# Rescheduling the differential mixer's post-normalisation, its transposes, the value copies and the first output-projection add

A Trainium2 kernel in raw Bass, reviewed for correctness before it was run.

## The reference

~~~python
import math
import jax, jax.numpy as jnp
from jax import lax
import numpy as np
D_MODEL = 2048
BATCH = 1
SEQ = 256
DEPTH = 2
CHUNK = 64
HEAD_DIM = 64
ROPE_THETA = 10000.0
EPS = 1e-6
NEG_INF = -1e30
A_HEADS = 8
A_BACK = 8
REL_CLIP = 128
A_WIDTH = A_HEADS * HEAD_DIM
B_HEADS = 16
B_KV_HEADS = 2
B_GROUP = B_HEADS // B_KV_HEADS
WINDOW = 128
B_BACK = WINDOW // CHUNK - 1
B_WIDTH = B_HEADS * HEAD_DIM
B_KV_WIDTH = B_KV_HEADS * HEAD_DIM
C_HEADS = 4
C_DIM = HEAD_DIM
C_VDIM = 2 * HEAD_DIM
C_WIDTH = C_HEADS * C_VDIM
Q_BLOCK = 128
MIX_WIDTH = A_WIDTH + B_WIDTH + C_WIDTH
IN_COLS = [A_WIDTH, A_WIDTH, A_WIDTH, B_WIDTH, B_KV_WIDTH, B_KV_WIDTH, C_WIDTH, C_WIDTH, C_WIDTH]
IN_WIDTH = sum(IN_COLS)
D_FF = 4 * D_MODEL
kernel_name = "hybrid_chunk_streaming_encoder"
def rmsnorm(x, g):
    xf = x.astype(jnp.float32)
    y = xf * lax.rsqrt(jnp.mean(xf * xf, axis=-1, keepdims=True) + EPS)
    return (y * g.astype(jnp.float32)).astype(x.dtype)
def rope_tables(seq, dtype):
    inv_freq = 1.0 / (ROPE_THETA ** (jnp.arange(0, HEAD_DIM, 2, dtype=jnp.float32) / HEAD_DIM))
    ang = jnp.arange(seq, dtype=jnp.float32)[:, None] * inv_freq[None, :]
    ang = jnp.concatenate([ang, ang], axis=-1)
    return jnp.cos(ang).astype(dtype), jnp.sin(ang).astype(dtype)
def apply_rope(x, cos, sin):
    shape = (1, x.shape[1]) + (1,) * (x.ndim - 3) + (x.shape[-1],)
    c, s = cos.reshape(shape), sin.reshape(shape)
    half = x.shape[-1] // 2
    rot = jnp.concatenate([-x[..., half:], x[..., :half]], axis=-1)
    return x * c + rot * s
def chunk_band(t, n_back):
    b, s, h, d = t.shape
    nc = s // CHUNK
    tc = t.reshape(b, nc, CHUNK, h, d)
    pad = jnp.pad(tc, ((0, 0), (n_back, 0), (0, 0), (0, 0), (0, 0)))
    return jnp.concatenate([pad[:, j:j + nc] for j in range(n_back + 1)], axis=2)
def band_valid(nc, n_back):
    c = jnp.arange(nc)[:, None]
    j = jnp.arange(n_back + 1)[None, :]
    return jnp.repeat((c - n_back + j) >= 0, CHUNK, axis=1)
def mixer_chunked_relbias(q, k, v, q_g, k_g, rel_bias):
    b, s, h, d = q.shape
    nc = s // CHUNK
    q = rmsnorm(q, q_g)
    k = rmsnorm(k, k_g)
    qc = q.reshape(b, nc, CHUNK, h, d)
    kb = chunk_band(k, A_BACK)
    vb = chunk_band(v, A_BACK)
    scores = jnp.einsum('bnqhd,bnkhd->bnhqk', qc, kb).astype(jnp.float32) * (d ** -0.5)
    band_len = (A_BACK + 1) * CHUNK
    rel = (A_BACK * CHUNK + jnp.arange(CHUNK))[:, None] - jnp.arange(band_len)[None, :]
    idx = jnp.clip(rel, -REL_CLIP, REL_CLIP) + REL_CLIP
    scores = scores + rel_bias.astype(jnp.float32)[:, idx][None, None]
    valid = band_valid(nc, A_BACK)
    scores = jnp.where(valid[None, :, None, None, :], scores, NEG_INF)
    p = jax.nn.softmax(scores, axis=-1)
    out = jnp.einsum('bnhqk,bnkhd->bnqhd', p.astype(v.dtype), vb)
    return out.reshape(b, s, h * d)
def mixer_swa_sinks(q, k, v, q_g, k_g, sinks, cos, sin):
    b, s, h, d = q.shape
    nc = s // CHUNK
    q = apply_rope(rmsnorm(q, q_g), cos, sin)
    k = apply_rope(rmsnorm(k, k_g), cos, sin)
    qc = q.reshape(b, nc, CHUNK, B_KV_HEADS, B_GROUP, d)
    kb = chunk_band(k, B_BACK)
    vb = chunk_band(v, B_BACK)
    scores = jnp.einsum('bnqhgd,bnjhd->bnhgqj', qc, kb).astype(jnp.float32) * (d ** -0.5)
    valid = band_valid(nc, B_BACK)
    scores = jnp.where(valid[None, :, None, None, None, :], scores, NEG_INF)
    sink = jnp.broadcast_to(
        sinks.astype(jnp.float32).reshape(1, 1, B_KV_HEADS, B_GROUP, 1, 1),
        scores.shape[:-1] + (1,))
    p = jax.nn.softmax(jnp.concatenate([scores, sink], axis=-1), axis=-1)[..., :-1]
    out = jnp.einsum('bnhgqj,bnjhd->bnqhgd', p.astype(v.dtype), vb)
    return out.reshape(b, s, h * d)
def mixer_diff(q, k, v, q_g, k_g, lq1, lk1, lq2, lk2, subln_g, lam_init, cos, sin):
    b, s = q.shape[0], q.shape[1]
    q = apply_rope(rmsnorm(q, q_g), cos, sin)
    k = apply_rope(rmsnorm(k, k_g), cos, sin)
    lam = (jnp.exp(jnp.sum(lq1.astype(jnp.float32) * lk1.astype(jnp.float32)))
           - jnp.exp(jnp.sum(lq2.astype(jnp.float32) * lk2.astype(jnp.float32))) + lam_init)
    outs = []
    for i in range(s // Q_BLOCK):
        kend = (i + 1) * Q_BLOCK
        qi = q[:, i * Q_BLOCK:kend]
        ki = k[:, :kend]
        vi = v[:, :kend]
        scores = jnp.einsum('bqhpd,bkhpd->bhpqk', qi, ki).astype(jnp.float32) * (C_DIM ** -0.5)
        q_chunk = (i * Q_BLOCK + jnp.arange(Q_BLOCK)) // CHUNK
        k_chunk = jnp.arange(kend) // CHUNK
        allowed = k_chunk[None, :] <= q_chunk[:, None]
        scores = jnp.where(allowed[None, None, None], scores, NEG_INF)
        p = jax.nn.softmax(scores, axis=-1)
        diff = p[:, :, 0] - lam * p[:, :, 1]
        outs.append(jnp.einsum('bhqk,bkhd->bqhd', diff.astype(v.dtype), vi))
    out = jnp.concatenate(outs, axis=1)
    out = rmsnorm(out, subln_g) * (1.0 - lam_init)
    return out.reshape(b, s, C_WIDTH)
def setup_inputs(seed: int = 0) -> dict:
    key = jax.random.key(seed)
    ks = jax.random.split(key, 20)
    f32 = jnp.float32
    def nrm(k, shape, scale):
        return jax.random.normal(k, shape, f32) * scale
    def gain(k, shape):
        return 1.0 + 0.02 * jax.random.normal(k, shape, f32)
    L = DEPTH
    return {
        "x": jax.random.normal(ks[0], (BATCH, SEQ, D_MODEL), f32),
        "norm1_g": gain(ks[1], (L, D_MODEL)),
        "w_in": nrm(ks[2], (L, D_MODEL, IN_WIDTH), D_MODEL ** -0.5),
        "a_qnorm_g": gain(ks[3], (L, HEAD_DIM)),
        "a_knorm_g": gain(ks[4], (L, HEAD_DIM)),
        "a_rel_bias": nrm(ks[5], (L, A_HEADS, 2 * REL_CLIP + 1), 0.1),
        "b_qnorm_g": gain(ks[6], (L, HEAD_DIM)),
        "b_knorm_g": gain(ks[7], (L, HEAD_DIM)),
        "b_sinks": nrm(ks[8], (L, B_HEADS), 0.5),
        "c_qnorm_g": gain(ks[9], (L, C_DIM)),
        "c_knorm_g": gain(ks[10], (L, C_DIM)),
        "c_lambda_q1": nrm(ks[11], (L, C_DIM), 0.1),
        "c_lambda_k1": nrm(ks[12], (L, C_DIM), 0.1),
        "c_lambda_q2": nrm(ks[13], (L, C_DIM), 0.1),
        "c_lambda_k2": nrm(ks[14], (L, C_DIM), 0.1),
        "c_subln_g": gain(ks[15], (L, C_VDIM)),
        "w_out": nrm(ks[16], (L, MIX_WIDTH, D_MODEL), MIX_WIDTH ** -0.5),
        "norm2_g": gain(ks[17], (L, D_MODEL)),
        "w_up": nrm(ks[18], (L, D_MODEL, D_FF), D_MODEL ** -0.5),
        "w_down": nrm(ks[19], (L, D_FF, D_MODEL), D_FF ** -0.5),
    }
def reference(x, norm1_g, w_in, a_qnorm_g, a_knorm_g, a_rel_bias, b_qnorm_g, b_knorm_g, b_sinks,
              c_qnorm_g, c_knorm_g, c_lambda_q1, c_lambda_k1, c_lambda_q2, c_lambda_k2, c_subln_g,
              w_out, norm2_g, w_up, w_down):
    b, s, _ = x.shape
    cos, sin = rope_tables(s, x.dtype)
    splits = np.cumsum(IN_COLS)[:-1].tolist()
    for l in range(DEPTH):
        h = rmsnorm(x, norm1_g[l])
        proj = h @ w_in[l]
        aq, ak, av, bq, bk, bv, cq, ck, cv = jnp.split(proj, splits, axis=-1)
        out_a = mixer_chunked_relbias(
            aq.reshape(b, s, A_HEADS, HEAD_DIM), ak.reshape(b, s, A_HEADS, HEAD_DIM),
            av.reshape(b, s, A_HEADS, HEAD_DIM), a_qnorm_g[l], a_knorm_g[l], a_rel_bias[l])
        out_b = mixer_swa_sinks(
            bq.reshape(b, s, B_HEADS, HEAD_DIM), bk.reshape(b, s, B_KV_HEADS, HEAD_DIM),
            bv.reshape(b, s, B_KV_HEADS, HEAD_DIM), b_qnorm_g[l], b_knorm_g[l], b_sinks[l], cos, sin)
        lam_init = 0.8 - 0.6 * math.exp(-0.3 * l)
        out_c = mixer_diff(
            cq.reshape(b, s, C_HEADS, 2, C_DIM), ck.reshape(b, s, C_HEADS, 2, C_DIM),
            cv.reshape(b, s, C_HEADS, C_VDIM), c_qnorm_g[l], c_knorm_g[l],
            c_lambda_q1[l], c_lambda_k1[l], c_lambda_q2[l], c_lambda_k2[l], c_subln_g[l],
            lam_init, cos, sin)
        mixed = jnp.concatenate([out_a, out_b, out_c], axis=-1)
        x = x + mixed @ w_out[l]
        h2 = rmsnorm(x, norm2_g[l])
        x = x + jnp.square(jax.nn.relu(h2 @ w_up[l])) @ w_down[l]
    return x
_drawn_inputs = setup_inputs
def setup_inputs(seed=0):
    import zlib
    import numpy as np
    out = dict(_drawn_inputs(seed))
    spreads = {}
    factors = {'norm1_g': 3.223,
     'a_qnorm_g': 8.0,
     'a_knorm_g': 8.0,
     'a_rel_bias': 6.883,
     'b_qnorm_g': 8.0,
     'b_knorm_g': 8.0,
     'b_sinks': 8.0,
     'c_qnorm_g': 5.85,
     'c_knorm_g': 5.398,
     'c_lambda_q1': 4.092,
     'c_lambda_q2': 3.028,
     'c_lambda_k2': 2.67,
     'c_subln_g': 6.217}
    for name, (base, spread) in spreads.items():
        noise = np.random.default_rng([zlib.crc32(name.encode()), seed]).standard_normal(out[name].shape)
        drawn = base * np.exp(spread * noise) if base else spread * noise
        out[name] = __import__('jax').numpy.asarray(drawn.astype(out[name].dtype))
    for name, factor in factors.items():
        out[name] = (out[name] * factor).astype(out[name].dtype)
    return out
~~~

## The kernel before

This version passed the check below.

Parts that the change does not touch are left out, as marked.

~~~python
from contextlib import ExitStack
import concourse.bass as bass
import numpy as np
from concourse import mybir
F32 = mybir.dt.float32
F32R = mybir.dt.float32r
I32 = mybir.dt.int32
ALU = mybir.AluOpType
ACT = mybir.ActivationFunctionType
AX_X = mybir.AxisListType.X
P = 128
D = 2048
SEQ = 256
DEPTH = 2
CHUNK = 64
HD = 64
EPS = 1e-6
MASKED = -8e30
RT = SEQ // P
KT = D // P
IN_W = 4352
D_FF = 4 * D
CW = 512
REL = 128
RB = 2 * REL + 1
EXT = 384
PROJ = [("Cq", 2816, 512), ("Ck", 3328, 512), ("Cv", 3840, 512), ("Bkv", 2560, 256), ("Bq0", 1536, 512),
        ("Bq1", 2048, 512), ("Aq", 0, 512), ("Ak", 512, 512), ("Av", 1024, 512)]
NPROJ = len(PROJ)
UPC = 8
QK = [0, 1, 3, 4, 5, 6, 7]
ROPED = [0, 1, 3, 4, 5]
PU = NPROJ * UPC
PAIRS_CB, PAIRS_A = [6, 7, 2, 3, 4, 5], [0, 1]
OUT = ([(c, k) for c in (0, 1) for k in PAIRS_CB] + [(c, k) for k in PAIRS_A for c in (0, 1)]
       + [(c, k) for c in (2, 3) for k in PAIRS_CB + PAIRS_A])
OUT_LAST = {c: PU + max(i for i, u in enumerate(OUT) if u[0] == c) for c in range(4)}
UP0 = PU + len(OUT)
LOOP0 = UP0 + 32
LOOPS, LOOP_UNITS = 3, 64
DOWN3 = LOOP0 + LOOPS * LOOP_UNITS
UNITS = DOWN3 + 32
AHEAD = 4
RAWS = 8
FIRST_LOADS = 4
CHUNKS = NPROJ + 4 + 48
EVICTIONS = [(CHUNKS - 1) // 2, CHUNKS // 2]
LOOP_EVICTIONS = 6
POOL_UNITS = list(range(58, 88, 3))
VECTOR_SPLITS = UNITS - len(POOL_UNITS)
JOBS = 32
C_SCORES = [24, 26, 31, 33, 35, 37, 39, 41]
SCORES = {**{s: j for j, s in enumerate(C_SCORES)}, **{49 + j: 8 + j for j in range(16)}, **{69 + j: 24 + j for j in range(8)}}
EXPS = {s + 1: j for s, j in SCORES.items()}
COMBINE = {32: 0, 35: 1, 39: 2, 43: 3}
FILLS = 28
PROBS_T = {**{s: h for h, s in enumerate((33, 37, 41, 45))}, **{51 + j: 4 + j for j in range(16)}, **{71 + j: 20 + j for j in range(8)}}
VALUES = {s + 2: f for s, f in PROBS_T.items()}
POST_C = 48
QUARTERS = {**{57 + 4 * q: q for q in range(4)}, 77: 4, 81: 5}
QUARTER_SLOT = [2, 0, 1, 2, 0, 1]
T_USE = {**{n + 2: ("x1", 5 + n) for n in range(3)}, 13: ("qk", 0, 0), 14: ("qk", 0, 1), 22: ("qk", 1, 0), 23: ("qk", 1, 1),
         38: ("qk", 3, 0), 45: ("qk", 4, 0), 46: ("qk", 4, 1), 52: ("mixC", 6), 55: ("mixC", 7), 53: ("qk", 5, 0),
         54: ("qk", 5, 1), 58: ("mix", 2), 59: ("qk", 6, 0), 60: ("qk", 6, 1), 62: ("mix", 3), 66: ("mix", 4),
         67: ("qk", 7, 0), 68: ("qk", 7, 1), 70: ("mix", 5), 79: ("mix", 0), 82: ("mix", 1)}
for _c in range(4):
    for _n in range(2):
        T_USE[OUT_LAST[_c] + 2 + _n + (1 if _c == 1 else 0)] = ("x2", 2 * _c + _n)
for _c in range(2):
    for _n in range(2):
        T_USE[DOWN3 + 16 + 4 * _c + 3 + 2 + _n] = ("x1", 2 * _c + _n)
T_USE[DOWN3 + 16 + 8 + 3 + 2] = ("x1", 4)
T_STEPS = sorted(T_USE)
T_NUMBER = {s: n for n, s in enumerate(T_STEPS)}
T_USES = len(T_STEPS)
T_BEFORE = 6
PANEL_STEPS = [s for s in T_STEPS if T_USE[s][0] != "qk"]
PANEL_NUMBER = {s: n for n, s in enumerate(PANEL_STEPS)}
PANELS = len(PANEL_STEPS)
PANELS_BEFORE = 5
PANEL_OF_MIX = {T_USE[s][1]: n for n, s in enumerate(PANEL_STEPS) if T_USE[s][0] in ("mix", "mixC")}
FIRST_X2 = min(n for n, s in enumerate(PANEL_STEPS) if T_USE[s][0] == "x2")
MIX_SOURCES = {6: 0, 7: 0, 2: 1, 3: 2, 4: 3, 5: 4, 0: 5, 1: 6}
NORM_STEP = {0: 13, 1: 22, 3: 38, 4: 45, 5: 53, 6: 58, 7: 66}
NORM_AT = {s: c for c, s in NORM_STEP.items()}
STATS_AT = {8 * c + 7 + 1: c for c in QK}
TURNS_AT = {**{8 * c + 7 + 2 + n: (c, [n]) for c in ROPED for n in range(3)}, **{8 * c + 7 + 2: (c, [0, 1, 2]) for c in (6, 7)}}
HEADS_AT = (5, 7, 8)
EXPS_X1, EXPS_X2 = 0, {OUT_LAST[c] + 1: c for c in range(4)}
EXPS_X1_LATE = {DOWN3 + 16 + 4 * c + 4: c for c in range(3)}
G1, G1_NEXT, G2, A_GAIN, SUBLN, NLAM, SINK, NSINK, ONE, PARS = 0, 16, 32, 48, 49, 50, 51, 67, 83, 84
R_G1, R_G2, R_AQ, R_AK, R_SUB, ROWS = 0, 32, 64, 66, 68, 70
C_ID, C_MASK, C_MASKB, C_COS, C_SIN, CONSTS = 0, 128, 384, 640, 704, 768
BIG = 3.0e38
def lam_init(layer):
    return 0.8 - 0.6 * float(np.exp(-0.3 * layer))
def vector_splits(n):
    return n - sum(u < n for u in POOL_UNITS)
def before(n, parity):
    return (n - 1) // 2 if parity == 0 else n // 2
def encoder(nc, x_in, norm1_g, w_in, a_qnorm_g, a_knorm_g, a_rel_bias, b_qnorm_g, b_knorm_g, b_sinks, c_qnorm_g,
            c_knorm_g, c_lambda_q1, c_lambda_k1, c_lambda_q2, c_lambda_k2, c_subln_g, w_out, norm2_g, w_up, w_down,
            consts, out):
    with ExitStack() as ctx:
        def sb(name, shape, dt=F32):
            return ctx.enter_context(nc.sbuf_tensor(name, shape, dt))
        def sem(name):
            return ctx.enter_context(nc.semaphore(name))
# ... lines 109 to 111 left out
        raw_ring = sb("raw_ring", [P, RAWS, 2, CW])
        w_hi = sb("w_hi", [P, AHEAD, 2, CW], F32R)
        w_lo = sb("w_lo", [P, AHEAD, 2, CW], F32R)
        head_in = sb("head_in", [P, RT * CW])
        head_sq = sb("head_sq", [P, RT * CW])
# ... lines 117 to 141 left out
        acc = ctx.enter_context(nc.psum_tensor("acc", [P, 4, CW], F32))
        ps_s = ctx.enter_context(nc.psum_tensor("ps_s", [P, CW], F32))
        ps_p = ctx.enter_context(nc.psum_tensor("ps_p", [P, CW], F32))
        ps_v = ctx.enter_context(nc.psum_tensor("ps_v", [P, CW], F32))
        ps_t = ctx.enter_context(nc.psum_tensor("ps_t", [P, CW], F32))
        ext_dram = nc.dram_tensor("ext_bias", (DEPTH, 8, EXT), F32, kind="Internal").ap()
        ident = const[:, C_ID:C_ID + P]
        start_banks = [acc[:, n, :] for n in range(4)] + [ps_t[:, :]]
        def banks(n):
            return [acc[:, 2 * (n % 2) + r, :] for r in range(RT)] if n else [ps_s[:, :], ps_p[:, :]]
        raw_loaded = [sem(f"raw_loaded{i}") for i in range(RAWS)]
        hi_ready = sem("hi_ready")
        split_done = sem("split_done")
        pool_split = sem("pool_split")
        unit_done = sem("unit_done")
        evicted = [sem("evicted0"), sem("evicted1")]
        first_out = sem("first_out")
        summed = sem("summed")
# ... lines 160 to 190 left out
        H_CHUNKS = 16
        class Place:
            def __init__(self, l, i=None):
                self.l, self.i = l, i
            def at(self, per_layer, n, per_turn=0):
                v = self.l * per_layer + n
                return v if self.i is None else v + self.i * per_turn
            def unit(self, u):
                return self.at(UNITS, u, LOOP_UNITS)
            def evictions(self, chunk):
                p = chunk % 2
                return self.at(EVICTIONS[p], before(chunk, p) + 1, LOOP_EVICTIONS)
# ... lines 203 to 248 left out
        def _(sp):
            def load(pl, u, w, width, offset, cols):
                at = sp.snap(offset)
                if u - RAWS in POOL_UNITS:
                    sp.wait_ge(pool_split, pl.at(len(POOL_UNITS), POOL_UNITS.index(u - RAWS) + 1))
                else:
                    sp.wait_ge(split_done, pl.at(VECTOR_SPLITS, vector_splits(u - RAWS + 1) + RAWS, LOOP_UNITS))
# ... lines 256 to 320 left out
            for c in range(4):
                n = CHUNKS - 4 + c
                sp.wait_ge(evicted[n % 2], Place(DEPTH - 1).evictions(n) + 1)
                sp.dma_start(out[0, :, c * CW:(c + 1) * CW].rearrange("(r p) n -> p r n", p=P),
                             x[:, :, c * CW:(c + 1) * CW]).then_inc(stored, 16)
            sp.wait_ge(stored, 16 * 4)
        @block.tensor
        def _(pe):
# ... lines 329 to 332 left out
            def unit_is_split(pl, u):
                if u in POOL_UNITS:
                    pe.wait_ge(pool_split, pl.at(len(POOL_UNITS), POOL_UNITS.index(u) + 1))
                else:
                    pe.wait_ge(split_done, pl.at(VECTOR_SPLITS, vector_splits(u + 1) + RAWS, LOOP_UNITS))
            def rows_unit(pl, u, src, kts, chunk, first, last, cols):
                slot, p, bank = u % AHEAD, chunk % 2, banks(chunk)
                if first and chunk:
                    pe.wait_ge(evicted[p], pl.evictions(chunk))
                if first and not chunk:
                    pe.wait_ge(maxed, pl.at(JOBS, 1))
                    pe.wait_ge(pt_copied, pl.at(FILLS, 1))
                unit_is_split(pl, u)
                for j, kt in enumerate(kts):
                    for r in range(RT):
                        mm = three_passes(bank[r][:, 0:cols], src[0][:, kt, r * P:(r + 1) * P],
                                          src[1][:, kt, r * P:(r + 1) * P], w_hi[:, slot, j, 0:cols],
                                          w_lo[:, slot, j, 0:cols], first and j == 0, last and j == 1)
                mm.then_inc(unit_done, 1)
            def up_unit(pl, u, k, chunk):
                slot, p = u % AHEAD, chunk % 2
                if k == 0:
                    pe.wait_ge(evicted[p], pl.evictions(chunk))
                unit_is_split(pl, u)
                for j in range(2):
                    for f in range(4):
# ... lines 359 to 364 left out
                        mm = pe.matmul(o, lo, xt[0][:, kt, :], start=False, stop=last, skip_group_check=True)
                mm.then_inc(unit_done, 1)
            def transposes(blocks, bank=ps_t):
                for n, b in enumerate(blocks):
# ... lines 369 to 372 left out
            def use_t(pl, s):
                use = T_USE[s]
                if use[0] == "qk":
                    c = use[1]
                    pe.wait_ge(normed, pl.at(len(QK), QK.index(c) + 1))
                    if c == 3:
                        blocks = [head_sq[:, r * SEQ + g * P:r * SEQ + (g + 1) * P] for g in range(2) for r in range(RT)]
# ... lines 380 to 389 left out
                else:
                    c = use[1] // 2
                    n = NPROJ + c if use[0] == "x2" else CHUNKS - 4 + c
                    if use[0] == "x1" and c >= 2 and s < PU:
                        pe.wait_ge(evicted[n % 2], pl.at(EVICTIONS[n % 2], 1))
                    else:
                        pe.wait_ge(evicted[n % 2], Place(pl.l).evictions(n) + 1)
                    blocks = x_panel(use[1])
                pe.wait_ge(t_free, pl.at(T_USES, T_BEFORE + T_NUMBER[s]))
# ... lines 399 to 419 left out
            def transpose_probs(pl, f):
# ... lines 421 to 428 left out
                mm.then_inc(pt_ready, 1)
            def values(pl, f):
                if f < 4:
                    v, dv, chunk = [v_ca[:, t, f * P:(f + 1) * P] for t in range(RT)], P, 2
# ... lines 433 to 435 left out
                else:
                    v, dv, chunk = [v_ca[:, t, (f - 20) * HD:(f - 19) * HD] for t in range(RT)], HD, 8
                pe.wait_ge(evicted[chunk % 2], pl.evictions(chunk) + 1)
                pe.wait_ge(pt_copied, pl.at(FILLS, f + 2))
                pe.wait_ge(pv_copied, pl.at(FILLS, f + 1))
# ... lines 441 to 461 left out
            def mlp(pl, s, part, buf, c, k, n):
# ... lines 463 to 466 left out
                else:
                    if k == 0 and c % 4 == 0:
                        done = (4 if s >= DOWN3 else 0) + 2 * (buf + 1) + (8 if s >= DOWN3 else 0)
                        pe.wait_ge(h_done, pl.at(H_CHUNKS, done, 4))
                    rows_unit(pl, s, ht, (8 * buf + 2 * k, 8 * buf + 2 * k + 1), n, k == 0, k == 3, CW)
                if s in T_USE:
                    use_t(pl, s)
            pe.sem_inc(unit_done, AHEAD)
            pe.wait_ge(ident_loaded, 16)
            pe.wait_ge(g1_loaded, 16)
# ... lines 477 to 487 left out
        def _(act):
            def split_hi(pl, u, cols=CW):
                act.wait_ge(raw_loaded[u % RAWS], pl.at(16 * UNITS // RAWS, 16 * (u // RAWS + 1), 16 * LOOP_UNITS // RAWS))
                act.wait_ge(unit_done, pl.unit(u + 1))
                act.copy(w_hi[:, u % AHEAD, :, 0:cols], raw_ring[:, u % RAWS, :, 0:cols]).then_inc(hi_ready, 1)
            def hi_of_panel(pl, s, n=None):
                if n is None:
# ... lines 495 to 503 left out
            def square_x(pl, which, c, count, waits):
                for s, v in waits:
                    act.wait_ge(s, v)
                for r in range(RT):
                    if count is not None or r:
                        act.wait_ge(x_squared, r if count is None else count + r)
                    act.activation(junk, x[:, r, c * CW:(c + 1) * CW], ACT.Square,
                                   accum_out=x_sums[:, which, r, c:c + 1]).then_inc(x_squared, 1)
            def evict_proj(pl, c):
                name, _, cols = PROJ[c]
                p, bank = c % 2, banks(c)
                act.wait_ge(unit_done, pl.unit(8 * c + 8 + AHEAD))
                if c == 0:
                    act.wait_ge(ext_stored, 16)
                    act.wait_ge(rstd_ready, pl.at(2, 1))
                for r in range(RT):
# ... lines 520 to 524 left out
                    else:
                        dst = v_ca[:, r, :] if name in ("Cv", "Av") else head_in[:, r * CW:(r + 1) * CW]
                        src = bank[r]
                        if name not in ("Cv", "Av"):
                            act.activation(head_sq[:, r * CW:(r + 1) * CW], src, ACT.Square, scale=scale)
                    last = act.activation(dst, src, ACT.Copy, scale=scale)
                last.then_inc(evicted[p] if c else first_out, 1)
            def copy_qk(pl, s):
                _, c, r = T_USE[s]
# ... lines 534 to 537 left out
                dst = qk_t[{0: 0, 1: 1, 4: 2, 5: 1, 6: 0, 7: 1}[c]][:, :, r * P:(r + 1) * P]
                src = ps_t[:, :].rearrange("p (b q) -> p b q", b=4)
                if c == 7:
                    act.activation(dst, src, ACT.Copy, scale=cur[:, A_GAIN:A_GAIN + 1]).then_inc(t_free, 1)
                else:
                    act.copy(dst, src).then_inc(t_free, 1)
            def exponentials(pl, j):
                act.wait_ge(maxed, pl.at(JOBS, j + 2))
                s = probs[:, j % 3, :]
                act.activation(s[:, 0:P], s[:, 0:P], ACT.Exp, bias=neg_max[:, j, 0:1], scale=-1.0,
                               accum_out=sums[:, j, 0:1])
                last = act.activation(s[:, P:3 * P], s[:, P:3 * P], ACT.Exp, bias=neg_max[:, j, 1:2], scale=-1.0,
                                      accum_out=sums[:, j, 1:2])
                if 8 <= j < 24:
                    h = j - 8
                    last = act.activation(sink_e[:, h, :], neg_max[:, j, :], ACT.Exp, bias=cur[:, SINK + h:SINK + h + 1])
                last.then_inc(exped, 1)
            def copy_values(pl, f):
                act.wait_ge(pv_ready, pl.at(FILLS, f + 1))
                if f < 4:
                    dst = mixed[:, 0:2, f * P:(f + 1) * P]
                    src = ps_v[:, 0:2 * P].rearrange("p (r d) -> p r d", r=RT)
                else:
                    q = (f - 4) // 4
                    dst = mixed[:, QUARTER_SLOT[q], :].rearrange("p (r h d) -> p r h d", r=RT, h=4)[:, :, f % 4, :]
                    src = ps_v[:, 0:P].rearrange("p (r d) -> p r d", r=RT)
                act.copy(dst, src).then_inc(pv_copied, 1)
            def mix(pl, s):
                u = s + AHEAD
                if s - 1 in PANEL_NUMBER:
                    hi_of_panel(pl, s - 1)
                if s in EXPS:
                    exponentials(pl, EXPS[s])
                split_hi(pl, u, PROJ[u // UPC][2] if u < PU else CW)
                if s == EXPS_X1:
                    square_x(pl, 0, 3, pl.at(16, 6), [(evicted[0], pl.at(EVICTIONS[0], 1))])
                if s in EXPS_X2:
                    c = EXPS_X2[s]
                    square_x(pl, 1, c, pl.at(16, 8 + 2 * c), [(evicted[(NPROJ + c) % 2], pl.evictions(NPROJ + c) + 1)])
                if s < PU and s % UPC == UPC - 1:
                    evict_proj(pl, s // UPC)
                if s in VALUES:
                    copy_values(pl, VALUES[s])
                if s in T_USE and T_USE[s][0] == "qk":
                    copy_qk(pl, s)
            def activations(pl, s, part, c, k, n):
                if part == "up" and k == UPC - 1:
                    act.wait_ge(unit_done, pl.unit(s + 1 + AHEAD))
                    act.activation(mlp_t[c % 2][:, :], acc[:, 2 * (n % 2):2 * (n % 2) + 2, :].rearrange("p b n -> p (b n)"),
                                   ACT.Relu).then_inc(evicted[n % 2], 1)
                late = late_chunk(s, part, c, k, 1)
                if late is not None:
                    q, count = late
                    act.wait_ge(relu2, pl.at(H_CHUNKS, count + 1, 4))
                    act.copy(ht[0][:, 4 * q:4 * q + 4, :].rearrange("p k n -> p (k n)"), mlp_t[q % 2][:, :]).then_inc(h_hi, 1)
            def mlp(pl, s, part, buf, c, k, n):
                if s - 1 in PANEL_NUMBER:
                    hi_of_panel(pl, s - 1)
                split_hi(pl, s + AHEAD)
                activations(pl, s, part, c, k, n)
                if s in EXPS_X2:
                    cc = EXPS_X2[s]
                    square_x(pl, 1, cc, pl.at(16, 8 + 2 * cc), [(evicted[(NPROJ + cc) % 2], pl.evictions(NPROJ + cc) + 1)])
                if s in EXPS_X1_LATE:
                    cc = EXPS_X1_LATE[s]
                    m = CHUNKS - 4 + cc
                    square_x(pl, 0, cc, pl.at(16, 16 + 2 * cc), [(evicted[m % 2], pl.evictions(m) + 1)])
            act.dma_start(const[:, C_ID:C_ID + P], consts[:, C_ID:C_ID + P]).then_inc(ident_loaded, 16)
            for g, row in ((a_qnorm_g, R_AQ), (a_knorm_g, R_AK)):
                act.dma_start(rows[row:row + DEPTH, :].rearrange("l (t d) -> l t d", t=2),
                              bass.AP(g.tensor, 0, [[HD, DEPTH], [0, 2], [1, HD]])).then_inc(rows_loaded, 16)
            act.dma_start(rows[R_SUB:R_SUB + DEPTH, :], c_subln_g).then_inc(rows_loaded, 16)
            act.dma_start(head_sq[0:DEPTH * 8, 0:RB], a_rel_bias.rearrange("l h n -> (l h) n")).then_inc(rel_loaded, 16)
            for n, g in enumerate((c_lambda_q1, c_lambda_k1, c_lambda_q2, c_lambda_k2)):
                act.dma_start(head_in[:, n * P:(n + 1) * P], bass.AP(g.tensor, 0, [[0, P], [1, P]])).then_inc(lam_loaded, 16)
            act.sem_inc(pv_copied, 1)
            start = Place(0)
            for n in range(PANELS_BEFORE):
                hi_of_panel(start, None, n)
                if n < AHEAD:
                    split_hi(start, n)
                if 0 < n < 4:
# ... lines 620 to 628 left out
        def _(dve):
# ... lines 630 to 634 left out
            def split_lo(pl, u, cols=CW):
                dve.wait_ge(hi_ready, pl.unit(u + 1))
                dve.tensor_tensor(w_lo[:, u % AHEAD, :, 0:cols], raw_ring[:, u % RAWS, :, 0:cols],
                                  w_hi[:, u % AHEAD, :, 0:cols].bitcast(F32), ALU.subtract).then_inc(split_done, 1)
            def rsqrt(dst, sq, n, scale):
                rsqrt_guess(sq, n, scale)
                for turn in range(3):
                    rsqrt_turn(dst, n, turn)
            def rsqrt_guess(sq, n, scale, at=(0, 1, 2)):
                v, a, y = (small[:, i, 0:n] for i in at)
                link(dve.tensor_scalar(v, sq, scale, EPS, ALU.mult, ALU.add))
                link(dve.tensor_scalar(a.bitcast(I32), v.bitcast(I32), 1, None, ALU.logical_shift_right))
                link(dve.tensor_scalar(y.bitcast(I32), a.bitcast(I32), -1.0, float(0x5F3759DF), ALU.mult, ALU.add))
            def rsqrt_turn(dst, n, turn, at=(0, 1, 2)):
                v, a, y = (small[:, i, 0:n] for i in at)
                link(dve.tensor_tensor(a, y, y, ALU.mult))
                link(dve.scalar_tensor_tensor(a, a, -0.5, v, ALU.mult, ALU.mult))
                link(dve.scalar_tensor_tensor(y if turn < 2 else dst, a, 1.5, y, ALU.add, ALU.mult))
            def panel_v(pl, s, n=None):
                if n is None:
# ... lines 655 to 658 left out
                    kind, k, g = use[0], use[1], cur
                    col = {"x1": G1 if s < PU else G1_NEXT, "x2": G2}.get(kind)
                    if col is not None:
                        gain = g[:, col + 2 * k:col + 2 * k + 2]
                    else:
                        col = SUBLN if kind == "mixC" else ONE
                        gain = bcast(g[:, col:col + 1], [P, 2])
                    dve.wait_ge(panel_done, pl.at(PANELS, PANELS_BEFORE + PANEL_NUMBER[s] - 1))
# ... lines 667 to 686 left out
            def row_norm(pl, which):
                dve.wait_ge(x_squared, pl.at(16, 8 if which == 0 else 16))
                tot = small[:, 3, 0:RT]
                link(dve.tensor_reduce(tot, x_sums[:, which, :, :], AX_X, ALU.add))
                if which == 0:
                    rsqrt(small[:, 4, 0:RT], tot, RT, 1.0 / D)
# ... lines 693 to 696 left out
            def head_sums(pl, c):
                n = 4 if c == 3 else 16
                if c:
                    dve.wait_ge(evicted[c % 2], pl.evictions(c) + 1)
                else:
                    dve.wait_ge(first_out, pl.l + 1)
                dve.tensor_reduce(small[:, 5, 0:n], head_sq[:, 0:n * HD].rearrange("p (g d) -> p g d", d=HD), AX_X,
                                  ALU.add).then_inc(summed, 1)
                dve.wait_ge(summed, pl.at(len(QK), QK.index(c) + 1))
                rsqrt_guess(small[:, 5, 0:n], n, 1.0 / HD, HEADS_AT)
            def head_turns(pl, c, turns):
                for turn in turns:
                    rsqrt_turn(small[:, 4, 0:4 if c == 3 else 16], 4 if c == 3 else 16, turn, HEADS_AT)
            def head_norm(pl, c):
                if c in ROPED:
                    dve.wait_ge(roped, pl.at(len(ROPED), ROPED.index(c) + 1))
                if c == 3:
                    for r in range(RT):
# ... lines 715 to 722 left out
            def mask_and_max(pl, j):
# ... lines 724 to 727 left out
                for r, (lo, n) in enumerate(((0, P), (P, SEQ))):
                    if j < 24:
                        col = C_MASK if j < 8 or r == 0 else C_MASKB
                        add = const[:, col + SEQ - n:col + SEQ]
                    else:
                        add = bass.AP(bias_t[:, :, :].tensor, (j - 24) * SEQ + n - 1, [[8 * SEQ, P], [-1, n]])
                    first = BIG if not 8 <= j < 24 else cur[:, NSINK + j - 8:NSINK + j - 7]
                    last = dve.tensor_tensor_reduce(probs[:, j % 3, lo:lo + n], ps_s[:, lo:lo + n], add, -0.125, first,
                                                    ALU.add, ALU.min, neg_max[:, j, r:r + 1])
                last.then_inc(maxed, 1)
            def combine(pl, h):
                j = 2 * h
                dve.wait_ge(exped, pl.at(JOBS, j + 2))
                f = small[:, 6, 0:4].rearrange("p (m r) -> p m r", m=2)
                link(dve.reciprocal(f, sums[:, j:j + 2, :]))
                link(dve.tensor_scalar(small[:, 6, 2:4], small[:, 6, 2:4], cur[:, NLAM:NLAM + 1], None, ALU.mult))
                a, b = probs[:, j % 3, :], probs[:, (j + 1) % 3, :]
                parts = ((0, P), (P, 3 * P))
                dve.tensor_scalar(b[:, 0:P], b[:, 0:P], small[:, 6, 2:3], None, ALU.mult)
                link(dve.tensor_scalar(b[:, P:3 * P], b[:, P:3 * P], small[:, 6, 3:4], None, ALU.mult))
                for r, (lo, hi) in enumerate(parts):
                    last = dve.scalar_tensor_tensor(a[:, lo:hi], a[:, lo:hi], small[:, 6, r:r + 1], b[:, lo:hi], ALU.mult, ALU.add)
                last.then_inc(combined, 1)
            def copy_probs(pl, f):
                dve.wait_ge(pt_ready, pl.at(FILLS, f + 1))
                dve.tensor_copy(probs_t[:, f % 2, :], ps_p[:, 0:3 * P]).then_inc(pt_copied, 1)
            def post_c(pl, part):
                if part == 0:
                    dve.wait_ge(pv_copied, pl.at(FILLS, 5))
                    for r in range(RT):
                        for h in range(4):
                            v = mixed[:, r, h * P:(h + 1) * P]
                            last = dve.tensor_tensor_reduce(
                                probs[:, :, :].rearrange("p s n -> p (s n)")[:, (4 * r + h) * P:(4 * r + h + 1) * P], v, v, 1.0, 0.0,
                                ALU.mult, ALU.add, small[:, 6, r * 4 + h:r * 4 + h + 1])
                    link(last)
                    rsqrt_guess(small[:, 6, 0:8], 8, 1.0 / P)
                else:
                    rsqrt_turn(small[:, 3, 0:8], 8, part - 1)
                if part == 3:
                    v = mixed[:, 0:2, :].rearrange("p r (h d) -> p (r h) d", h=4)
                    dve.tensor_tensor(v, v, small[:, 3, 0:8].unsqueeze(2).to_broadcast([P, 8, P]), ALU.mult).then_inc(mix_ready, 1)
            def quarter(pl, q):
                f = 4 + 4 * q
                dve.wait_ge(pv_copied, pl.at(FILLS, f + 5))
                j = f + 4
                den = sums[:, j:j + 4, :]
                if q < 4:
                    link(dve.tensor_tensor(den, den, sink_e[:, 4 * q:4 * q + 4, :], ALU.add))
                link(dve.reciprocal(small[:, 3, 0:8].rearrange("p (r h) -> p h r", r=RT), den))
                v = mixed[:, QUARTER_SLOT[q], :].rearrange("p (g d) -> p g d", d=HD)
                dve.tensor_tensor(v, v, small[:, 3, 0:8].unsqueeze(2).to_broadcast([P, 8, HD]), ALU.mult).then_inc(mix_ready, 1)
            def mix(pl, s):
                u = s + AHEAD
                if s - 1 in PANEL_NUMBER:
                    panel_lo(pl, s - 1)
                if s in COMBINE:
                    combine(pl, COMBINE[s])
                if POST_C <= s < POST_C + 4:
                    post_c(pl, s - POST_C)
                if s in STATS_AT:
                    head_sums(pl, STATS_AT[s])
                if s in NORM_AT:
                    head_norm(pl, NORM_AT[s])
                if s in QUARTERS:
                    quarter(pl, QUARTERS[s])
                if u not in POOL_UNITS:
                    split_lo(pl, u, PROJ[u // UPC][2] if u < PU else CW)
                if s == 0:
                    dve.tensor_copy(cur[:, :], par[:, pl.l, :]).then_inc(cur_ready, 1)
                    dve.wait_ge(cur_ready, pl.l + 1)
                if s == 5:
                    row_norm(pl, 0)
                if s in SCORES:
                    mask_and_max(pl, SCORES[s])
                if s in PROBS_T:
                    copy_probs(pl, PROBS_T[s])
                if s in T_USE and T_USE[s][0] != "qk":
                    panel_v(pl, s)
                if s in TURNS_AT:
                    head_turns(pl, *TURNS_AT[s])
                for c in range(4):
                    if OUT_LAST[c] == s:
                        n, p = NPROJ + c, (NPROJ + c) % 2
                        dve.wait_ge(unit_done, pl.unit(s + 1 + AHEAD))
                        dve.wait_ge(evicted[p], pl.evictions(n))
                        v = x[:, :, c * CW:(c + 1) * CW]
                        dve.tensor_tensor(v, acc[:, 2 * p:2 * p + 2, :], v, ALU.add).then_inc(evicted[p], 1)
            def mlp(pl, s, part, buf, c, k, n):
                if s - 1 in PANEL_NUMBER:
                    panel_lo(pl, s - 1)
                if s < UNITS - 1:
                    split_lo(pl, s + AHEAD)
                if s == UP0 + 2:
                    row_norm(pl, 1)
                if part == "down" and k == 3:
                    p = n % 2
                    if c == 0:
                        dve.wait_ge(rstd_ready, pl.at(2, 2))
                    dve.wait_ge(unit_done, pl.unit(s + 1 + AHEAD))
                    dve.wait_ge(evicted[p], pl.evictions(n))
                    for r in range(RT):
                        v = x[:, r, (c % 4) * CW:(c % 4 + 1) * CW]
                        last = dve.scalar_tensor_tensor(v, acc[:, 2 * p + r, :], rstd[:, 1, r:r + 1], v, ALU.mult, ALU.add)
                    last.then_inc(evicted[p], 1)
                if s == UNITS - 1:
                    split_lo(pl, s + AHEAD)
                late = late_chunk(s, part, c, k, 0)
                if late is not None:
                    q, count = late
                    m = n - 1
                    dve.wait_ge(evicted[m % 2], pl.evictions(m) + 1)
                    dve.tensor_tensor(mlp_t[q % 2][:, :], mlp_t[q % 2][:, :], mlp_t[q % 2][:, :], ALU.mult).then_inc(relu2, 1)
                late = late_chunk(s, part, c, k, 2)
                if late is not None:
                    q, count = late
                    dve.wait_ge(h_hi, pl.at(H_CHUNKS, count + 1, 4))
                    v = slice(4 * q, 4 * q + 4)
                    dve.tensor_tensor(ht[1][:, v, :].rearrange("p k n -> p (k n)"), mlp_t[q % 2][:, :],
                                      ht[0][:, v, :].bitcast(F32).rearrange("p k n -> p (k n)"), ALU.subtract).then_inc(h_done, 1)
                if s in PANEL_NUMBER:
                    panel_v(pl, s)
            dve.sem_inc(split_done, RAWS)
            dve.memset(bias_t[0:CHUNK, :, 0:CHUNK], MASKED)
            dve.memset(par[:, :, ONE:ONE + 1], 1.0)
            dve.wait_ge(t_ready, 1)
            dve.tensor_copy(par[:, :, G1:G1 + KT], ps_s[:, 0:DEPTH * KT].rearrange("p (l k) -> p l k", l=DEPTH)).then_inc(t_free, 1)
# ... lines 855 to 858 left out
            for n in range(PANELS_BEFORE):
                panel_lo(start, None, n)
                if n == 0:
                    dve.sem_inc(maxed, 1)
                    dve.sem_inc(pt_copied, 1)
                if n < AHEAD:
                    split_lo(start, n)
                if n + 2 < PANELS_BEFORE:
                    panel_v(start, None, n + 2)
                if n == 3:
                    dve.wait_ge(t_free, 1 + PANELS_BEFORE)
                    dve.wait_ge(x_loaded[2], 16)
                    dve.sem_inc(evicted[1], 1)
                    dve.wait_ge(x_loaded[3], 16)
                    dve.sem_inc(evicted[0], 1)
                    dve.wait_ge(rel_loaded, 16)
                    link(dve.tensor_scalar(head_sq[0:DEPTH * 8, 0:RB], head_sq[0:DEPTH * 8, 0:RB], 8.0, None, ALU.mult))
                    dve.tensor_copy(head_sq[0:DEPTH * 8, RB:EXT], bcast(head_sq[0:DEPTH * 8, RB - 1:RB], [DEPTH * 8, EXT - RB])).then_inc(ext_ready, 1)
                    dve.wait_ge(lam_loaded, 16 * 4)
                    for l in range(DEPTH):
                        for m in range(2):
                            a, b = (head_in[:, n * P + l * HD:n * P + (l + 1) * HD] for n in (2 * m, 2 * m + 1))
                            last = dve.tensor_tensor_reduce(head_in[:, CW + (2 * l + m) * HD:CW + (2 * l + m + 1) * HD], a, b, 1.0, 0.0,
                                                            ALU.mult, ALU.add, lam[:, 2 * l + m:2 * l + m + 1])
                    last.then_inc(lam_dot, 1)
            dve.wait_ge(rows_t, 1)
# ... lines 885 to 897 left out
            for l in range(DEPTH):
                link(dve.scalar_tensor_tensor(par[:, l, NLAM:NLAM + 1], lam[:, 2 * l + 1:2 * l + 2], -lam_init(l),
                                              lam[:, 2 * l:2 * l + 1], ALU.add, ALU.subtract))
            dve.sem_clear(dve_chain)
            with dve.Fori(0, DEPTH) as l:
# ... lines 903 to 906 left out
        def _(pool):
# ... lines 908 to 922 left out
            def chunk(l, c):
# ... lines 924 to 931 left out
                def table(rope, lo, m):
                    return rope[:, t, :, lo:lo + m].unsqueeze(2).to_broadcast([P, RT, heads, m])
                pool.wait_ge(summed, pl.at(len(QK), QK.index(c) + 1))
                pool.tensor_tensor(b[:, :, :, 0:half], a[:, :, :, half:HD], table(rope_s, 0, half), ALU.mult)
                link(pool.tensor_tensor(b[:, :, :, half:HD], a[:, :, :, 0:half], table(rope_s, half, half), ALU.mult))
                link(pool.tensor_tensor(a, a, table(rope_c, 0, HD), ALU.mult))
                pool.tensor_tensor(a[:, :, :, 0:half], a[:, :, :, 0:half], b[:, :, :, 0:half], ALU.subtract)
                pool.tensor_tensor(a[:, :, :, half:HD], a[:, :, :, half:HD], b[:, :, :, half:HD], ALU.add).then_inc(roped, 1)
            pool.wait_ge(const_loaded, 16)
            pool.wait_ge(misc_loaded, 16 * 5)
            with pool.Fori(0, DEPTH) as l:
# ... lines 943 to 947 left out
                for n, u in enumerate(POOL_UNITS):
                    pool.wait_ge(hi_ready, pl.unit(u + 1))
                    pool.tensor_tensor(w_lo[:, u % AHEAD, :, :], raw_ring[:, u % RAWS, :, :],
                                       w_hi[:, u % AHEAD, :, :].bitcast(F32), ALU.subtract).then_inc(pool_split, 1)
                pool.sem_clear(pool_chain)
_INS = ["x", "norm1_g", "w_in", "a_qnorm_g", "a_knorm_g", "a_rel_bias", "b_qnorm_g", "b_knorm_g", "b_sinks", "c_qnorm_g",
# ... lines 954 to 969 left out
def kernel(**inputs):
# ... lines 971 to 974 left out
    for name in _INS + ["consts"]:
        a = np.ascontiguousarray(_constants() if name == "consts" else inputs[name])
        arrays[f"in_{name}_dram"] = a
        args.append(nc.dram_tensor(f"in_{name}_dram", a.shape, mybir.dt.from_np(a.dtype), kind="ExternalInput").ap())
    args.append(nc.dram_tensor("out_0_dram", (1, SEQ, D), F32, kind="ExternalOutput").ap())
# ... lines 980 to 983 left out
~~~

## The change

The change removes stalls around the projection and attention steps by moving work to steps where its inputs are already available. The four parts of the C mixer's sub-layer norm go from steps 48–51 to 51, 52, 54 and 55, and the two panels that consume them go to steps 55 and 56. ScalarE drains the value bank before a projection eviction when both fall on one step. VectorE adds the first output-projection chunk into the residual before the next weight split instead of at the end of the step.

~~~diff
--- before.py
+++ after.py
@@ -55,13 +55,13 @@
 COMBINE = {32: 0, 35: 1, 39: 2, 43: 3}
 FILLS = 28
 PROBS_T = {**{s: h for h, s in enumerate((33, 37, 41, 45))}, **{51 + j: 4 + j for j in range(16)}, **{71 + j: 20 + j for j in range(8)}}
 VALUES = {s + 2: f for s, f in PROBS_T.items()}
-POST_C = 48
+POST_C = [51, 52, 54, 55]
 QUARTERS = {**{57 + 4 * q: q for q in range(4)}, 77: 4, 81: 5}
 QUARTER_SLOT = [2, 0, 1, 2, 0, 1]
 T_USE = {**{n + 2: ("x1", 5 + n) for n in range(3)}, 13: ("qk", 0, 0), 14: ("qk", 0, 1), 22: ("qk", 1, 0), 23: ("qk", 1, 1),
-         38: ("qk", 3, 0), 45: ("qk", 4, 0), 46: ("qk", 4, 1), 52: ("mixC", 6), 55: ("mixC", 7), 53: ("qk", 5, 0),
+         38: ("qk", 3, 0), 45: ("qk", 4, 0), 46: ("qk", 4, 1), 55: ("mixC", 6), 56: ("mixC", 7), 53: ("qk", 5, 0),
          54: ("qk", 5, 1), 58: ("mix", 2), 59: ("qk", 6, 0), 60: ("qk", 6, 1), 62: ("mix", 3), 66: ("mix", 4),
          67: ("qk", 7, 0), 68: ("qk", 7, 1), 70: ("mix", 5), 79: ("mix", 0), 82: ("mix", 1)}
 for _c in range(4):
     for _n in range(2):
@@ -573,11 +573,14 @@
                     square_x(pl, 0, 3, pl.at(16, 6), [(evicted[0], pl.at(EVICTIONS[0], 1))])
                 if s in EXPS_X2:
                     c = EXPS_X2[s]
                     square_x(pl, 1, c, pl.at(16, 8 + 2 * c), [(evicted[(NPROJ + c) % 2], pl.evictions(NPROJ + c) + 1)])
-                if s < PU and s % UPC == UPC - 1:
+                evicts = s < PU and s % UPC == UPC - 1
+                if evicts:
+                    if s in VALUES:
+                        copy_values(pl, VALUES[s])
                     evict_proj(pl, s // UPC)
-                if s in VALUES:
+                if s in VALUES and not evicts:
                     copy_values(pl, VALUES[s])
                 if s in T_USE and T_USE[s][0] == "qk":
                     copy_qk(pl, s)
             def activations(pl, s, part, c, k, n):
@@ -776,22 +779,31 @@
                     link(dve.tensor_tensor(den, den, sink_e[:, 4 * q:4 * q + 4, :], ALU.add))
                 link(dve.reciprocal(small[:, 3, 0:8].rearrange("p (r h) -> p h r", r=RT), den))
                 v = mixed[:, QUARTER_SLOT[q], :].rearrange("p (g d) -> p g d", d=HD)
                 dve.tensor_tensor(v, v, small[:, 3, 0:8].unsqueeze(2).to_broadcast([P, 8, HD]), ALU.mult).then_inc(mix_ready, 1)
+            def add_out(pl, s):
+                c = [c for c in range(4) if OUT_LAST[c] == s][0]
+                n, p = NPROJ + c, (NPROJ + c) % 2
+                dve.wait_ge(unit_done, pl.unit(s + 1 + AHEAD))
+                dve.wait_ge(evicted[p], pl.evictions(n))
+                v = x[:, :, c * CW:(c + 1) * CW]
+                dve.tensor_tensor(v, acc[:, 2 * p:2 * p + 2, :], v, ALU.add).then_inc(evicted[p], 1)
             def mix(pl, s):
                 u = s + AHEAD
                 if s - 1 in PANEL_NUMBER:
                     panel_lo(pl, s - 1)
                 if s in COMBINE:
                     combine(pl, COMBINE[s])
-                if POST_C <= s < POST_C + 4:
-                    post_c(pl, s - POST_C)
+                if s in POST_C:
+                    post_c(pl, POST_C.index(s))
                 if s in STATS_AT:
                     head_sums(pl, STATS_AT[s])
                 if s in NORM_AT:
                     head_norm(pl, NORM_AT[s])
                 if s in QUARTERS:
                     quarter(pl, QUARTERS[s])
+                if s == OUT_LAST[0]:
+                    add_out(pl, s)
                 if u not in POOL_UNITS:
                     split_lo(pl, u, PROJ[u // UPC][2] if u < PU else CW)
                 if s == 0:
                     dve.tensor_copy(cur[:, :], par[:, pl.l, :]).then_inc(cur_ready, 1)
@@ -805,15 +817,10 @@
                 if s in T_USE and T_USE[s][0] != "qk":
                     panel_v(pl, s)
                 if s in TURNS_AT:
                     head_turns(pl, *TURNS_AT[s])
-                for c in range(4):
-                    if OUT_LAST[c] == s:
-                        n, p = NPROJ + c, (NPROJ + c) % 2
-                        dve.wait_ge(unit_done, pl.unit(s + 1 + AHEAD))
-                        dve.wait_ge(evicted[p], pl.evictions(n))
-                        v = x[:, :, c * CW:(c + 1) * CW]
-                        dve.tensor_tensor(v, acc[:, 2 * p:2 * p + 2, :], v, ALU.add).then_inc(evicted[p], 1)
+                if s in OUT_LAST.values() and s != OUT_LAST[0]:
+                    add_out(pl, s)
             def mlp(pl, s, part, buf, c, k, n):
                 if s - 1 in PANEL_NUMBER:
                     panel_lo(pl, s - 1)
                 if s < UNITS - 1:
~~~

## The check

The check is the build for the chip, then a run in the instruction-level simulator with its race detector on. The run must end, and the outputs must be finite and agree with the reference within bounds. The ways it can end:

A. it passes
B. a data race: two accesses to the same memory (SBUF, PSUM or DRAM) that nothing orders, a PSUM bank conflict among them
C. a semaphore race: a wait that different increments can meet, or an increment or clear that is not ordered with a wait and can change what the wait sees
D. deadlock or hang: instructions wait on each other for ever, whether the build finds the cycle, the simulator stops, or the run times out
E. NaN or inf turns up in an output or on the way
F. wrong values: finite, but they differ from the reference by more than the check allows
G. a read of memory that was never written or still holds another tile's data, or an access out of bounds
H. the build refuses the kernel: no space, an operand or instruction that the hardware rules do not allow, or a check of the builder such as low-precision accumulation
I. the chip stops the program with an error

## The review, before the run

**Least trusted place: `post_c(pl, 0)` at its new step, and its scratch.**

Part 0 sums squares with `tensor_tensor_reduce`. Its elementwise output goes to `probs[:, :, :].rearrange("p s n -> p (s n)")[:, (4 * r + h) * P:...]`. That covers flat columns 0 to 1023 of `probs`, the ring used by the score jobs through `probs[:, j % 3, :]`. Each slot is at least 384 wide, because `exponentials` reads `s[:, P:3 * P]`. Whatever the exact width, the scratch covers all of slot 0.

At step 48 the ring was idle. The last C job was masked at step 41. `pv_copied >= FILLS*l + 5` proves all four C value products were copied, so the C transposes were finished. Job 8 did not start until step 49.

At step 51 the ring is live:
- `SCORES` has job 8 at step 49 (slot 2), job 9 at step 50 (slot 0) and job 10 at step 51 (slot 1).
- `EXPS` has ScalarE exponentiating job 8 at step 50 and job 9 at step 51, in place.
- `PROBS_T` has step 51 as fill 4, the first B fill, so PE begins transposing the B jobs there.

VectorE order is: step 50 `mask_and_max(9)` writes slot 0 and increments `maxed`. Step 51 then runs `post_c(0)` before `split_lo`, `mask_and_max(10)` and `copy_probs(4)`.

The only cross-engine wait in `post_c(0)` is `dve.wait_ge(pv_copied, pl.at(FILLS, 5))`, met by copies 0–3, the last at step 47. ScalarE's job 9 exponentials wait only for `maxed >= JOBS*l + 11`, already raised at step 50.

VectorE's most recent `hi_ready` wait, for unit 54, follows only ScalarE's step 50 work. It cannot cover the step 51 exponentials. VectorE's squares into slot 0 and ScalarE's in-place Exp on slot 0 are therefore unordered. The Trainium skill's "Architecture — The Big Picture" page says engines run in parallel and synchronise only through semaphores; none joins these two.

If slots are 384 wide, flat 768–1023 also hits slot 2, where fill 4's transpose may still be reading. Even with lucky timing, the squares replace job 9's scores, so B attention would be wrong. The detector should report this in layer 0, before any output comparison.

**Checked and found safe**
- `small`: post_c keeps rows 0, 1, 2, 6 and 3 over steps 51–55. Head turns use rows 4, 5, 7 and 8; `combine` ends at 43; `quarter` starts at 57.
- `mixed` slots 0 and 1: fill 8 first overwrites slot 0 at step 57. `copy_values(8)` waits for `pv_ready`, from PE work after the transposes at 55 and 56.
- `mix_ready`: part 3 increments it at step 55 before `panel_v(55)`. PE waits for it for panel 6, then for panel 7 at 56. Source order is unchanged.
- `t_free` and `panel_done`: the numbers are rebuilt from the sorted dictionary. Step 56 runs `panel_lo` for 55 before `panel_v` for 56.
- Value copy before eviction: the collisions are s = 39, 47, 55 and 63. Fill 6 at s = 55 needs `copy_probs(6)` from step 53 and copy 5 from step 54. Neither needs the eviction now behind it, so there is no cycle.
- `add_out` for chunk 0 at s = 86: it waits for unit 86, and `split_hi(90)` already needs that same completion. Unit 86 was split at step 82. The next `T_USE` is 88, and no PE work at 86 waits on VectorE's step 86 work. The `evicted[1]` count is unchanged.
- Remaining `add_out` calls keep their place. 95 and 103 match `OUT_LAST` for chunks 2 and 3, and step 103 is still in `mix`, since `UP0` is 104.
- Shapes, dtypes, allocations and total increments are unchanged.

A repair would give the squares scratch outside the ring, or keep part 0 before `mask_and_max(8)`.

Chances: A 4%, B 87%, C 1%, D 2%, E 1%, F 4%, G 1%, H 0%, I 0%.

Forecast: B

## The result

The version failed with a data race.

~~~text
RaceCondition: Single-core race (core 0)
WRITE(probs) without proper synchronization with prior op WRITE(probs) which is Activation instruction #137, but this WRITE is only synchronized with Activation instructions through #136.
Prior Instruction I-8344 : ACT Activation wait:S[maxed]>=R[Activation_tmp_8341] out=[dt.float32@probs_set:[[1152, 128], [1, 128]], dt.float32@sums_set+18:[[64, 128], [1, 1]]] in=[dt.float32@probs_set:[[1152, 128], [1, 128]], dt.float32@neg_max_set+18:[[64, 128], [1, 1]], -1, 0] func=ActivationFunctionType.Exp 
Current Instruction I-10577 : DVE TENSOR_TENSOR_REDUCE wait:S[pv_copied]>=R[DVE_tmp_10574] out=[dt.float32@probs_set:[[1152, 128], [1, 128]], dt.float32@small_set+96:[[144, 128], [1, 1]]] in=[dt.float32@mixed_set:[[1536, 128], [1, 128]], dt.float32@mixed_set:[[1536, 128], [1, 128]], 0, 1] isa_opcode=174 verify=True op_name=TENSOR_TENSOR_REDUCE rd1_en=True subdim=0 shape=CustomDveShape.TTSS imm2=0.0 row=1 perf_max=0 stateful=False 
~~~

## The repair

A later version passed the same check. Against the failing version:

~~~diff
--- before.py
+++ after.py
@@ -755,19 +755,19 @@
                 dve.wait_ge(pt_ready, pl.at(FILLS, f + 1))
                 dve.tensor_copy(probs_t[:, f % 2, :], ps_p[:, 0:3 * P]).then_inc(pt_copied, 1)
             def post_c(pl, part):
                 if part == 0:
                     dve.wait_ge(pv_copied, pl.at(FILLS, 5))
                     for r in range(RT):
                         for h in range(4):
                             v = mixed[:, r, h * P:(h + 1) * P]
                             last = dve.tensor_tensor_reduce(
-                                probs[:, :, :].rearrange("p s n -> p (s n)")[:, (4 * r + h) * P:(4 * r + h + 1) * P], v, v, 1.0, 0.0,
+                                panel[:, :, :, :].rearrange("p s k q -> p (s k q)")[:, (4 * r + h) * P:(4 * r + h + 1) * P], v, v, 1.0, 0.0,
                                 ALU.mult, ALU.add, small[:, 6, r * 4 + h:r * 4 + h + 1])
                     link(last)
                     rsqrt_guess(small[:, 6, 0:8], 8, 1.0 / P)
                 else:
                     rsqrt_turn(small[:, 3, 0:8], 8, part - 1)
                 if part == 3:
                     v = mixed[:, 0:2, :].rearrange("p r (h d) -> p (r h) d", h=4)
                     dve.tensor_tensor(v, v, small[:, 3, 0:8].unsqueeze(2).to_broadcast([P, 8, P]), ALU.mult).then_inc(mix_ready, 1)
             def quarter(pl, q):
~~~

## Why

The fault is a scratch buffer that was free at the old step and is in use at the new one. `post_c(pl, 0)` needs only the accumulated sums in `small[:, 6, ...]`. It sends the elementwise squares to `probs[:, :, :].rearrange("p s n -> p (s n)")`, columns 0 to 1023. The message gives a partition step of 1152 for `probs_set`, so the ring has three slots of 384 columns. The eight squares therefore cover all of slots 0 and 1 and the first 256 columns of slot 2.

The message's offsets identify both instructions.
- **Prior:** the Exp writes `sums_set+18`. With two entries per job, that is `sums[:, 9, 0:1]`, so job 9, whose slot is `probs[:, 9 % 3, :]`, slot 0.
- **Current:** the `TENSOR_TENSOR_REDUCE` writes `small_set+96`. Rows of `small` are 16 wide (144 over nine rows, as inferred), so this is `small[:, 6, 0]`. Its inputs sit at offset 0 of `mixed`, so it is the first of the eight squares (r = 0, h = 0).

Both write `probs` from offset 0.

Order of events:
1. At step 50, VectorE runs `mask_and_max` for job 9, which fills slot 0 and raises `maxed`.
2. At step 51, ScalarE runs `exponentials` for job 9, in place, behind `act.wait_ge(maxed, pl.at(JOBS, j + 2))`.
3. Also at step 51, VectorE reaches `post_c` through `if s in POST_C:`, ahead of its split. Its one cross-engine wait is `dve.wait_ge(pv_copied, pl.at(FILLS, 5))`, met by the four C value copies, the last at step 47.

VectorE's latest proof of ScalarE progress is the `hi_ready` wait in `split_lo` for unit 54. ScalarE issues that copy last in step 50, and job 9's first Exp comes next. This fits "only synchronized with Activation instructions through #136", although the listing of #136 is not shown.

At the old `POST_C = 48` there was no conflict. The C jobs had ended and job 8 entered the ring only at step 49.

The repair changes one expression: the scratch becomes `panel[:, :, :, :].rearrange("p s k q -> p (s k q)")`. By the printed schedule, panel steps before 51 are 2, 3 and 4, and the next is 55. ScalarE's use of the third panel at step 5 comes before its split of unit 9, which VectorE has long since waited for. The bodies of `panel_v` and `hi_of_panel` are partly left out, so the passing run carries the rest.

This cures the fault. A wait on `exped` for job 9 would probably satisfy this one report and still lose data, because the squares would overwrite probabilities that fill 5 (step 52 in `PROBS_T`) transposes (not run). `panel` removes the overwrite itself.

`POST_C = [51, 52, 54, 55]`, the mixC steps 55 and 56, the reordered `copy_values` and `add_out` all remain in the repaired version. They are therefore sound as far as the check goes. The step change exposed the fault, but the schedule itself did not have to be withdrawn.

The run stopped at the first conflict. It does not show whether the squares in slot 2 also race with PE's transposes of job 8, nor how far the outputs would have moved.

## On a chip

It would do harm on a chip. The Trainium skill's "Architecture — The Big Picture" page says engines run in parallel and meet only at semaphores, so the squares and the Exp could land in slot 0 in either order. By the printed code, either order spoils job 9, the second B head, before its probabilities are transposed; no chip run is shown.

## The review in hindsight

The review forecast the right letter and named the exact pair. The deciding step was to list what the ring holds at step 51 rather than only check that `post_c`'s inputs were ready. It then showed that the `hi_ready` wait for unit 54 "follows only ScalarE's step 50 work". The tool's #136 and #137 agree with that bound.

Two small points. The review left the slot width open ("Whatever the exact width"), which was fair because the declaration is left out; the message's 1152 settles it at 384. It also expected the report "in layer 0", and the message names no layer.

One of its proposed repairs put the scratch outside the ring, which is what the passing version does.

## What to carry to other kernels

When an operation is moved to another step, check its throwaway outputs as carefully as its inputs and real results. A scratch area borrowed from a ring is free only while the slots it covers hold no live data, so list the ring's writers and readers at the new step, slot by slot. Then find the last wait that covers the other engine and see which instruction of that engine comes next. If the borrowed area holds live data, a further wait may quiet the race while the data is still lost; move the scratch to a buffer that is idle at that step, and check that the buffer's users on other engines are ordered against the scratch writes.
